# A change to a kernel

A Trainium2 kernel in raw Bass. Each change is traced through the code before it is run; then its result is given, and at the end why.

## The inputs

From the reference program:

~~~python
D_MODEL = 2048
BATCH = 1
SEQ = 256
DEPTH = 1
DEC_BATCH = 8
DEC_SEQ = 4
PAST_LEN = 1024
PAGE_SIZE = 128
D_MIX = D_MODEL
D_SSD = D_MIX // 2
SSD_HEAD_DIM = 64
SSD_HEADS = D_SSD // SSD_HEAD_DIM
SSD_GROUPS = 2
SSD_STATE = 128
SSD_CONV = 4
SSD_CHUNK = 128
CONV_DIM = D_SSD + 2 * SSD_GROUPS * SSD_STATE
D_ATT = D_MIX - D_SSD
ATT_HEAD_DIM = 128
ATT_HEADS = D_ATT // ATT_HEAD_DIM
Q_BLOCK = 128
SB_BIAS_INIT = -7.0
D_FF = 5632
FFN_CONV = 3
IN_DIM = D_SSD + CONV_DIM + SSD_HEADS + 3 * D_ATT
EPS = 1e-6
kernel_name = 'hybrid_ssd_stickbreak_convffn_step'
~~~

The reference program's inputs, by name, type and shape:

~~~text
x_prompt: float32 [1, 256, 2048]
x_sample: float32 [8, 4, 2048]
c_prompt: float32 [1, 2048]
c_sample: float32 [8, 2048]
cache_k: float32 [1, 80, 128, 8, 128]
cache_v: float32 [1, 80, 128, 8, 128]
page_table: int32 [8, 8]
state_ssm: float32 [1, 8, 16, 64, 128]
state_conv: float32 [1, 8, 3, 1536]
state_ffn_conv: float32 [1, 8, 2, 11264]
w_ada: float32 [1, 2048, 12288]
b_ada: float32 [1, 12288]
g_pre_mix: float32 [1, 2048]
g_post_mix: float32 [1, 2048]
g_pre_ffn: float32 [1, 2048]
g_post_ffn: float32 [1, 2048]
w_in: float32 [1, 2048, 5648]
conv_w: float32 [1, 4, 1536]
conv_b: float32 [1, 1536]
dt_bias: float32 [1, 16]
a_log: float32 [1, 16]
d_skip: float32 [1, 16]
g_ssd_norm: float32 [1, 1024]
sb_bias: float32 [1, 8]
w_out: float32 [1, 2048, 2048]
w_ffn_in: float32 [1, 2048, 11264]
ffn_conv_w: float32 [1, 3, 11264]
ffn_conv_b: float32 [1, 11264]
w_ffn_out: float32 [1, 5632, 2048]
~~~

## The kernel

This version passes the check below. Parts that the changes do not touch are left out, as marked.

~~~python
from contextlib import ExitStack
import concourse.bass as bass
from concourse import mybir
F32 = mybir.dt.float32
F32R = mybir.dt.float32r
I32 = mybir.dt.int32
ALU = mybir.AluOpType
ACT = mybir.ActivationFunctionType
ds = bass.ds
P = 128
SSD_CHUNK = 128
KCONV = 4
# ... lines 13 to 23 left out
        self.eng, self.sem, self.base, self.n = eng, sem, 0, 0
# ... lines 25 to 31 left out
    def link(self, ins):
        self.mark(ins)
        self.settle()
    def enter(self, i, first, per):
        self.outer, self.per = self.value(), per
# ... lines 37 to 58 left out
def hybrid_step(nc, x_prompt, x_sample, c_prompt, c_sample, cache_k, cache_v, page_table, state_ssm, state_conv,
# ... lines 60 to 63 left out
    _, SEQ, DM = x_prompt.shape
    NB, LS, _ = x_sample.shape
    TS = NB * LS
# ... lines 67 to 69 left out
    _, _, HS, PD, NS = state_ssm.shape
    DSSD = HS * PD
    SC = DSSD // P
    CD = conv_w.shape[2]
    XC = CD // P
    G = (CD - DSSD) // (2 * NS)
    GCH = SC // G
    _, NPOOL, PAGE, HA, DH = cache_k.shape
# ... lines 78 to 87 left out
    COL_DT = DSSD + CD
# ... lines 89 to 111 left out
    assert NT == 2 and TS == 32 and SEQ == 256 and PD == 64 and NS == P and DH == P and PAGE == P
    assert ZX_GROUPS == 5 and QKV_GROUPS == 6 and KC == 16 and FC % MC == 0 and G == 2 and NPG == 8
    ctx = ExitStack()
    with ctx:
        BASE = -(-nc.sbuf_base // 32) * 32
        at = lambda name, shape, off, dt=F32: nc.alloc_sbuf_tensor_at(name, shape, dt, offset=BASE + off)
        CH = T * 4
        UNIT = QC * GC * 4
        WREG = RING * UNIT
# ... lines 121 to 137 left out
        ident = keep("ident", [P, P])
# ... lines 139 to 159 left out
        D = cur[0]
# ... lines 161 to 174 left out
        hf = at("hf", [P, QC, T], D + 91648)
        wdt = at("wdt", [P, KC, HS], D + 87552)
        arow = at("arow", [P, GC], D + 89600)
        dtraw = at("dtraw", [HS, T], D + 99840)
        pages = at("pages", [P, PLACES, HA, DH], D)
        kstage = at("kstage", [P, NT + 1, DATT], 0)
        vtok = at("vtok", [P, NT + 1, DATT], D + 87552)
        kt_a, kt_b = (at(n, [P, 2, HA, P], off) for n, off in (("kt_a", WREG), ("kt_b", 22528)))
        oT = at("oT", [P, AC, T], WREG + 8192)
        pz = [at(f"pz{k}", [P, 3 * P], D + 78336 + 1536 * k) for k in range(2)]
        pa = [at(f"pa{k}", [P, 3 * P], D + 84480 + 1536 * k) for k in range(2)]
        psp = [at(f"psp{k}", [P, 3 * P], D + 33792 + 1536 * k) for k in range(2)]
        pw = [at(f"pw{k}", [P, 3 * P], D + 81408 + 1536 * k) for k in range(2)]
        o_new = at("o_new", [P, HA, TS], WREG + 25088)
        dz, da, dsp = (at(n, [P, NPG, HA, LS], WREG + 26624 + 1024 * i) for i, n in enumerate(("dz", "da", "dsp")))
        dw = at("dw", [P, 2, NPG, HA, LS], WREG + 18432)
        ccol = at("ccol", [P, 3, 27, 4], WREG + 26624)
        cout = at("cout", [27 * 4, 3, P], WREG + 26624 + 1536)
        zrow = at("zrow", [P, 2, P], WREG + 17408)
        later_pages = at("later_pages", [P, NPG, HA, LS], WREG + 21504)
        qmask = at("qmask", [P, HA * (HQ + LS)], WREG + 22528)
        orow = at("orow", [P, 2, P], D + 32768)
        sp_new = at("sp_new", [TS, HA, TS], WREG + 30848)
        xc = at("xc", [P, XC, T], D)
        xraw = at("xraw", [P, XC, T], 0)
        ctmp = at("ctmp", [P, XC, TS], 13824)
        dtT, dA_T, t1, t2, t3 = (at(n, [HS, T], 15360 + CH * i) for i, n in enumerate(("dtT", "dA_T", "t1", "t2", "t3")))
        xdt_tok = at("xdt_tok", [P, NT + 1, DSSD], D + 87552)
        xde_s = at("xde_s", [TS, DSSD], D + 26112)
        B_tok = at("B_tok", [P, NT + 1, G, NS], D + 33792)
        yoff_s = at("yoff_s", [P, SC, TS], D + 32256)
        xde = at("xde", [P, 3, DSSD], D + 46080)
# ... lines 207 to 216 stand in the diff
        hnew = at("hnew", [P, 2, SC, NS], WREG)
        eaE = at("eaE", [P, SC, P + TS], WREG + 8192)
        cbm = at("cbm", [P, G, T], WREG + 28800)
        dec, sco = ([at(f"{n}{k}", [P, 2, NT, P], off) for k, off in enumerate(o)]
                    for n, o in (("dec", (D + 22016, D + 24064)), ("sco", (WREG + 20224, WREG + 22528))))
        h1T = at("h1T", [P, DSSD], D + 46080)
        acT = at("acT", [HS, T], WREG + 31104)
        bm_s = at("bm_s", [TS, G, NS], D + 30208)
        ytmp = at("ytmp", [P, SC, P], WREG + 15616)
        rg = at("rg", [P, G, T], D + 55296)
        sq1 = at("sq1", [P, SC, T], D + 46080)
        yhi = at("yhi", [P, SC, T], D, F32R)
        ylo = at("ylo", [P, SC, T], D + SC * CH, F32R)
        mT = at("mT", [P, KC, T], D + 16 * CH)
        sq2 = at("sq2", [P, KC, T], D + 32 * CH)
        h2f = at("h2f", [P, KC, T], D + 48 * CH)
        h2hi = at("h2hi", [P, KC, T], D, F32R)
        h2lo = at("h2lo", [P, KC, T], D + 16 * CH, F32R)
        fT = at("fT", [P, KC, T], D + 32 * CH)
        UP = SEQ + KFFN - 1 + NB * (LS + KFFN - 1)
        ghi = at("ghi", [P, MC, T], D + 55296, F32R)
        glo = at("glo", [P, MC, T], D + 59904, F32R)
        fw = at("fw", [P, 4, 2, MC], D + 64512)
        ug = at("ug", [P, MC, UP], D + 73728)
        uv = at("uv", [P, MC, UP], D + 78624)
        cg = at("cg", [P, MC, UP], D + 83520)
        cv = at("cv", [P, MC, UP], D + 88416)
        pcol = at("pcol", [P, 2 * FC, 2], D + 93312)
        gt = at("gt", [P, MC, T], D + 94016)
        x2tok = at("x2tok", [P, NT + 1, DM], D)
        fcomp = at("fcomp", [P, 11, P], D + 24576)
        FREE = ring.slot[len(ring.slot) - RING - 1]
# ... lines 249 to 257 left out
        ps = ctx.enter_context(nc.psum_tensor("ps", [P, 8, 512], F32))
        def sem(name):
            return ctx.enter_context(nc.semaphore(name))
        raw_full = [sem(f"raw_full{j}") for j in range(DEPTHS[0])]
        hi_ready, lo_ready, w_used = sem("hi_ready"), sem("lo_ready"), sem("w_used")
        pair_full, pair_act, pair_dve = sem("pair_full"), sem("pair_act"), sem("pair_dve")
        ada_row, fold_full, mod_ready = sem("ada_row"), sem("fold_full"), sem("mod_ready")
        in_c, in_vec, in_ctx, in_x, in_misc = (sem(n) for n in ("in_c", "in_vec", "in_ctx", "in_x", "in_misc"))
        consts = sem("consts")
        pool_c, act_c, dve_c = sem("pool_c"), sem("act_c"), sem("dve_c")
        rows_T = sem("rows_T")
        rows_out, ctx_out = sem("rows_out"), sem("ctx_out")
        x_T, x_out = sem("x_T"), sem("x_out")
        c_ready = sem("c_ready")
        sq_ready, sum_ready, root_ready = sem("sq_ready"), sem("sum_ready"), sem("root_ready")
        xr_ready, hp_ready, hs_ready = sem("xr_ready"), sem("hp_ready"), sem("hs_ready")
        h_hi, h_lo = sem("h_hi"), sem("h_lo")
        dt_full, dt_out = sem("dt_full"), sem("dt_out")
        tok_full, ktok_out, vtok_out, tok_dma = sem("tok_full"), sem("ktok_out"), sem("vtok_out"), sem("tok_dma")
        ccol_ready, ccol_T, ccol_out, ccol_dma = sem("ccol_ready"), sem("ccol_T"), sem("ccol_out"), sem("ccol_dma")
        z_full, z_e, z_sp, tail_full, w_e, w_ready, o_full, o_out = (
            sem(n) for n in ("z_full", "z_e", "z_sp", "tail_full", "w_e", "w_ready", "o_full", "o_out"))
        z_na = sem("z_na")
        w_d = sem("w_d")
        page_full = [sem(f"page_full{j}") for j in range(PLACES)]
        kT_full, kT_act, kT_dve = sem("kT_full"), sem("kT_act"), sem("kT_dve")
        zrow_out, z_T, dn_suffix, orow_out, o_T = (sem(n) for n in ("zrow_out", "z_T", "dn_suffix", "orow_out", "o_T"))
        qb_ready, page_scored, page_summed = sem("qb_ready"), sem("page_scored"), sem("page_summed")
        dn_na, dn_e, dn_sp, dtail_full, dn_d, dn_w, do_out = (
            sem(n) for n in ("dn_na", "dn_e", "dn_sp", "dtail_full", "dn_d", "dn_w", "do_out"))
        ov_hi, ov_lo = sem("ov_hi"), sem("ov_lo")
        conv_done, silu_done = sem("conv_done"), sem("silu_done")
# ... lines 290 to 296 stand in the diff
        y_hi, y_lo = sem("y_hi"), sem("y_lo")
        x2_ready = sem("x2_ready")
        f_u, f_c, f_s, f_gt, f_hi, f_lo, f_ctx, f_col = (
            sem(n) for n in ("f_u", "f_c", "f_s", "f_gt", "f_hi", "f_lo", "f_ctx", "f_col"))
        out_dma = sem("out_dma")
        tile_full, tile_summed = sem("tile_full"), sem("tile_summed")
        gf_prompt, gf_sample, gf_T, gf_out = (sem(n) for n in ("gf_prompt", "gf_sample", "gf_T", "gf_out"))
        y_ready, y_dma = sem("y_ready"), sem("y_dma")
        fc_o = sem("fc_o")
        (dt_na, dt_act, dA_full, dA_ready, ac_full, ac_out, ac_exp, eaE_made,
         acE_full, xdt_full, xdt_out, B_full, bh_out, cbm_made, xde_made, yo_full, yo_out,
         z_silu, y_gated, ysq_ready, y_normed, f_add) = (
            sem(n) for n in ("dt_na", "dt_act", "dA_full", "dA_ready", "ac_full", "ac_out",
                             "ac_exp", "eaE_made", "acE_full", "xdt_full", "xdt_out", "B_full",
                             "bh_out", "cbm_made", "xde_made", "yo_full", "yo_out",
                             "z_silu", "y_gated", "ysq_ready", "y_normed", "f_add"))
        ysrow_out, ys_T_full = sem("ysrow_out"), sem("ys_T_full")
        ssm_dma, g1_ready, m_gained = sem("ssm_dma"), sem("g1_ready"), sem("m_gained")
        w_ada_v, w_in_v, w_out_v, w_fi_v, w_fo_v = w_ada[0], w_in[0], w_out[0], w_ffn_in[0], w_ffn_out[0]
        SH1, SC1, G1, SH2, SC2, G2 = (k * KC for k in range(6))
        V_PRE_MIX, V_POST_MIX = (0, MODC), (0, MODC + KC)
        V_PRE_FFN, V_POST_FFN = (1, 0), (1, KC)
        V_CW, V_CB, V_GS = 2 * KC, 2 * KC + KCONV * XC, 2 * KC + (KCONV + 1) * XC
        NPAGES = NB * NPG
        LAG = 13
        LAST_SLOT = NPAGES + LAG + 2
        PAGE_ORDER = [(kind, n - lag) for n in range(NPAGES + LAG) for kind, lag in (("k", 0), ("v", LAG)) if 0 <= n - lag < NPAGES]
        PAGE_PLACE = [(n if n < PLACES else n % 4) if kind == "k" else 4 + n % 4 for kind, n in PAGE_ORDER]
        OWN_BLOCK, FIRST_HEAD, EVERY = 2, 14, 6
        def place_of(kind, n):
            i = PAGE_ORDER.index((kind, n))
            return PAGE_PLACE[i], 16 * PAGE_PLACE[:i + 1].count(PAGE_PLACE[i])
# ... lines 329 to 381 left out
        def _(sp):
            pos = Place()
            def load(src):
                u = pos.u
                if ring.free[u]:
                    sp.wait_ge(w_used, ring.free[u])
                sp.dma_start(landed_at(u), src).then_inc(raw_full[ring.slot[u]], 16)
# ... lines 389 to 398 left out
                if kind == "a":
                    ada()
                else:
                    q, g = product_of(pos.g)
                    load(rows(w_in_v, q, g * GC if g < ZX_GROUPS else COL_Q + (g - ZX_GROUPS) * GC))
                    pos.g += 1
            sp.wait_ge(w_used, BEFORE_OUT)
            sp.wait_ge(in_misc, 16 * 6)
            for i, (kind, n) in enumerate(PAGE_ORDER):
                place = PAGE_PLACE[i]
                if place in PAGE_PLACE[:i]:
                    old, last = PAGE_ORDER[max(j for j in range(i) if PAGE_PLACE[j] == place)]
                    if old == "k":
                        sp.wait_ge(kT_full, 2 * (last + 1))
                    else:
                        sp.wait_ge(page_summed, last + 1)
                pg = sp.value_load(ptab[0:1, n:n + 1], min_val=0, max_val=NPOOL - 1)
                cache = cache_k if kind == "k" else cache_v
                sp.dma_start(pages[:, place], cache[0][ds(pg, 1)].rearrange("o k h d -> (o k) h d"))\
                    .then_inc(page_full[place], 16)
            sp.wait_ge(page_summed, NPAGES - 2)
            sp.wait_ge(tok_dma, 16 * 6)
            def mixing(kinds):
                for kind in kinds:
                    if kind == "a":
                        ada()
                    else:
                        q, g = product_of(pos.g)
                        load(rows(w_out_v, q, g * GC))
                        pos.g += 1
            for b in range(NB):
                if b == 2:
# ... lines 431 to 440 stand in the diff
            def fo(r):
                for n in range(RING):
                    load(w_fo_v[r * GC:(r + 1) * GC, n * GC:(n + 1) * GC].rearrange("(q p) n -> p q n", p=P))
            def round_(r, out):
                for s in range(2):
                    for j in range(RING):
                        load(rows(w_fi_v, j, r * GC + s * DFF))
                if out:
                    fo(r - 1)
            for r in range(FC // MC):
                round_(r, r > 0)
            fo(FC // MC - 1)
            for n in range(2 * NT + 2):
                t, late = divmod(n, 2)
                cols = slice(DM - GC, DM) if late else slice(0, DM - GC)
                sp.wait_ge(y_ready, n + 1)
                if t < NT:
                    sp.dma_start(y_prompt[0, t * P:(t + 1) * P, cols], x2tok[:, t, cols]).then_inc(y_dma, 16)
                else:
                    sp.dma_start(y_sample.rearrange("b t d -> (b t) d")[:, cols], x2tok[0:TS, t, cols]).then_inc(y_dma, 16)
            sp.wait_ge(y_dma, 16 * (2 * NT + 2))
        @block.gpsimd
        def _(pool):
            c = Count(pool, pool_c)
            ge, fill = ALU.is_ge, 0.0
            pool.memset(cs[:], 0.0).then_inc(consts, 1)
            for m, v in ((ident, 0.0), (fourth, 0.0), (ones, 1.0), (incl, 1.0), (later, 1.0), (cmask, 1.0), (sel, 1.0), (incl_s, 1.0),
                         (later_s, 1.0), (before_s, 1.0), (seq_of, 1.0)):
                c.mark(pool.memset(m[:], v))
            c.settle()
            def keep_where(m, pattern, base, cm):
                c.mark(pool.affine_select(out=m, in_=m, compare_op=ge, fill=fill, base=base, pattern=pattern,
                                          channel_multiplier=cm))
            c.mark(pool.affine_select(out=ident[:], in_=ident[:], compare_op=ALU.not_equal, fill=1.0, base=0,
# ... lines 475 to 483 left out
            keep_where(sel[:], [[P, SC], [1, P]], 0, -PD)
# ... lines 485 to 489 left out
            keep_where(sel[:], [[-P, SC], [-1, P]], PD - 1, PD)
# ... lines 491 to 543 left out
            pool.dma_start(ssm_prompt[0, 0].rearrange("(c a) d n -> (a d) c n", a=P // PD), hnew[:, 1]).then_inc(ssm_dma, 16)
            for b in range(NB):
                pool.wait_ge(hn_out, b + 1)
                pool.dma_start(ssm_sample[0, b].rearrange("(c a) d n -> (a d) c n", a=P // PD), hnew[:, b % 2])\
# ... lines 548 to 586 left out
        def _(pe):
            pos = Place()
            mm = nc.tensor.matmul
            def tr(out, in_, k):
                return nc.tensor.transpose(out, in_, ident[0:k, 0:k])
# ... lines 592 to 663 left out
            for k in range(KC):
                i = tr(ps[:, 1, 256 + k * NSEQ:256 + (k + 1) * NSEQ], crow[:, k * P:(k + 1) * P], NSEQ)
# ... lines 666 to 682 left out
            for k in range(KC):
                i = tr(ps[:, 0, k * TS:(k + 1) * TS], xrow[0:TS, NT, k * P:(k + 1) * P], TS)
            i.then_inc(x_T, 1)
            for n in range(4 * NT):
# ... lines 687 to 692 left out
                for m in range(4):
                    c0 = (g * 4 + m) * P
                    i = tr(ps[:, bank, m * P:(m + 1) * P], xrow[:, t, c0:c0 + P], P)
# ... lines 696 to 698 left out
            for n in range(2):
                k = P if n == 0 else 2 * KC + (KCONV + 1) * XC + SC
                i = tr(ps[:, 2, n * P:n * P + k], vrow[0:k, n, :], k)
# ... lines 702 to 723 left out
            for n in range(3):
                i = tr(ps[:, 3, n * 96:(n + 1) * 96], srow[0:96, n, :], 96)
            for n in range(4):
                i = tr(ps[:, 4, n * P:n * P + 2 * FC], vrow[0:2 * FC, 2 + n, :], 2 * FC)
            for n in range(11):
                i = tr(ps[:, (5, 6, 1)[n // 4], (n % 4) * P:(n % 4 + 1) * P], frow[:, n, :], P)
# ... lines 730 to 743 left out
            for n in range(2 * (NT + 1)):
# ... lines 745 to 748 left out
                for h in range(HA):
                    i = tr(ps[0:w, 2 * (n % 4) + h // 4, (h % 4) * P:(h % 4 + 1) * P],
# ... lines 751 to 754 left out
            for c in range(3):
                i = tr(ps[0:108, 4, c * P:(c + 1) * P], ccol[:, c].rearrange("p r g -> p (r g)"), P)
# ... lines 757 to 771 left out
            def tail(k):
                pe.wait_ge(z_sp, k + 1)
                o, sp = ps[:, 6], psp[k % 2]
# ... lines 775 to 777 left out
                else:
                    mm(o[:, 0:3 * P], later[:], sp[:], start=True, stop=True)
                    i = mm(o[:, P:2 * P], ones[:], sp[:, 2 * P:3 * P], start=False, stop=True, skip_group_check=True)
# ... lines 781 to 798 left out
            def page_T(n):
# ... lines 800 to 805 left out
                for half in range(2):
                    if 2 * n + half >= 3:
                        pe.wait_ge(*keys_out[2 * n + half - 3])
                    for j in range(4):
                        i = tr(ps[:, keys_bank(n, half), j * P:(j + 1) * P], pages[:, place, 4 * half + j, :], P)
# ... lines 811 to 824 left out
            def scores_T(f):
# ... lines 826 to 828 left out
                tr(ps[:, 3, (f % 2) * P:(f % 2 + 1) * P], zrow[:, f % 2, :], P).then_inc(z_T, 1)
# ... lines 830 to 852 left out
            def sums_T(b, n):
# ... lines 854 to 857 left out
                for half in range(2):
                    i = tr(ps[:, 5, half * P:(half + 1) * P], orow[:, half, :], P)
                i.then_inc(o_T, 1)
            def step_rows():
                pe.wait_ge(zrow_out, NPAGES // 4)
                pe.wait_ge(dt_na, 2)
                for t in range(NT + 1):
                    w = P if t < NT else TS
                    tr(ps[0:w, 2, t * HS:(t + 1) * HS], dA_T[:, t * P:t * P + w], HS)
                    i = tr(ps[0:w, 2, P + t * HS:P + (t + 1) * HS], dtT[:, t * P:t * P + w], HS)
# ... lines 868 to 878 left out
            def x_rows(t):
# ... lines 880 to 886 left out
                for c in range(SC):
                    i = tr(ps[0:w, bank + c // 4, (c % 4) * P:(c % 4 + 1) * P], xc[:, c, t * P:t * P + w], P)
                i.then_inc(xdt_full, 1)
            def b_times_c():
                pe.wait_ge(dn_d, NB)
                pe.wait_ge(ac_exp, 1)
                for g in range(G):
                    for t in range(NT + 1):
                        w = P if t < NT else TS
                        i = mm(ps[0:w, 3 - g, t * P:t * P + w], xc[:, SC + g, t * P:t * P + w],
                               xc[:, SC + G + g, t * P:t * P + w], start=True, stop=True)
                i.then_inc(B_full, 1)
            def b_rows():
                pe.wait_ge(xdt_out, 2)
                for t in range(NT + 1):
                    w = P if t < NT else TS
                    for g in range(G):
                        i = tr(ps[0:w, 6 + t // 2, (t % 2) * G * NS + g * NS:(t % 2) * G * NS + (g + 1) * NS],
# ... lines 905 to 944 left out
            def first_state():
                pe.wait_ge(bh_out, 1)
                pe.wait_ge(xde_made, 1)
                for g in range(G):
                    i = mm(ps[:, 6 + g, :], B_tok[:, 0, g, :], xde[:, 0, g * GCH * P:(g + 1) * GCH * P], start=True, stop=True)
# ... lines 950 to 965 left out
            def y_diag(c):
# ... lines 967 to 969 left out
                for t in range(NT):
                    for a in range(2):
                        h = 2 * c + a
                        i = mm(ps[a * PD:(a + 1) * PD, 2 + c % 2, t * P:(t + 1) * P], xdt_tok[:, t, h * PD:(h + 1) * PD],
                               sco[c % 2][:, a, t, :], start=True, stop=True)
                i.then_inc(yd_full, 1)
            def y_samples():
                pe.wait_ge(sco_ready, 5)
                for c in range(SC):
                    for a in range(2):
                        h = 2 * c + a
                        i = mm(ps[a * PD:(a + 1) * PD, 1, c * TS:(c + 1) * TS], xdt_tok[0:TS, NT, h * PD:(h + 1) * PD],
                               sco_s[:, h, :], start=True, stop=True)
                i.then_inc(yd_full, 1)
            decay_sums(0)
            decay_sums(1)
            sample_sums()
            first_state()
            for c in range(SC):
                if c + 2 < SC:
                    decay_sums(c + 2)
                y_diag(c)
                if c == 1:
                    decays_of(6, range(0, 3))
                    decays_of(7, range(3, 6))
                if c == 3:
                    pe.wait_ge(eaE_made, 1)
                    decays_of(6, range(6, SC))
            y_samples()
            pe.wait_ge(eaE_made, 3)
            for c in range(SC):
                i = mm(ps[:, 4 + c // 4, (c % 4) * P:(c % 4 + 1) * P], h1T[:, c * P:(c + 1) * P],
                       xc[:, SC + G + c // GCH, P:2 * P], start=True, stop=True)
            i.then_inc(yo_full, 1)
            for c in range(SC):
                o = ps[:, 6 + c // 4, (c % 4) * P:(c % 4 + 1) * P]
                mm(o, xde[:, 1, c * P:(c + 1) * P], B_tok[:, 0, c // GCH, :], start=True, stop=False)
                i = mm(o, xde[:, 2, c * P:(c + 1) * P], B_tok[:, 1, c // GCH, :], start=False, stop=True)
            i.then_inc(yo_full, 1)
# ... lines 1009 to 1019 stand in the diff
                pe.wait_ge(bm_ready, b + 2)
                if b:
                    pe.wait_ge(hn_out, b)
                for c in range(SC):
                    i = mm(ps[:, 2 + c // 4, (c % 4) * P:(c % 4 + 1) * P], xde_s[:, c * P:(c + 1) * P],
                           bm_s[:, c // GCH, :], start=True, stop=True)
                i.then_inc(hn_full, 1)
                if b + 1 < NB:
# ... lines 1028 to 1039 stand in the diff
            for kind in OUTPUT:
                if kind == "a":
                    if pos.ada == FIRST + MIXER.count("a"):
                        pe.wait_ge(root_ready, 1 + G)
                    ada()
                else:
                    n = pos.g - QUARTERS * PROJ_GROUPS
                    if n == 2 * OUT_GROUPS:
                        pe.wait_ge(y_lo, 1)
                    product(lambda k: (yhi[:, k, :], ylo[:, k, :]) if k < SC else (ohi[:, k - SC, :], olo[:, k - SC, :]))
                    if n == 0:
                        pe.wait_ge(ysq_ready, 1)
                        for g in range(G):
                            sums(sq1, range(g * GCH, (g + 1) * GCH), 6 + g)
            fold()
            pe.wait_ge(pair_dve, ALL_DVE)
            norm_sums(sq2)
            norm_sums(sq2)
            def by_rows(bank0, xs, first, last):
                u, g = pos.u, pos.g
                low, high = low_of(u), high_of(g)
                pe.wait_ge(lo_ready, g + 1)
                for q in range(QC):
                    if q % 2 == 0:
                        pe.wait_ge(h_lo, 4 + q // 2 + 1)
                    xh, xl = xs(q)
                    for m in range(MC):
                        o, cols = ps[:, bank0 + m, 0:T], slice(m * P, (m + 1) * P)
                        mm(o, high[:, q, cols], xh, start=(q == 0), stop=False)
                        mm(o, high[:, q, cols], xl, start=False, stop=False)
                        i = mm(o, low[:, q, cols], xh, start=False, stop=False)
                i.then_inc(w_used, 1)
# ... lines 1072 to 1120 left out
            def x2_rows(n):
# ... lines 1122 to 1125 left out
                for m in range(4):
                    i = tr(ps[0:w, 3 + n % 2, m * P:(m + 1) * P], xT[:, 4 * g + m, t * P:t * P + w], P)
                i.then_inc(x_T, 1)
            def gf_rows(k):
# ... lines 1130 to 1133 left out
                for t in range(NT + 1):
                    w = P if t < NT else TS
                    i = tr(ps[0:w, 5 + t, (k % 4) * P:(k % 4 + 1) * P], gf[:, k % 4, t * P:t * P + w], P)
                i.then_inc(gf_T, 1)
            def conv_rows():
                pe.wait_ge(f_col, 2 * ROUNDS + 1)
                pe.wait_ge(f_add, ADDED)
                for n in range(11):
                    i = tr(ps[:, 5 + n // 4, (n % 4) * P:(n % 4 + 1) * P], fcomp[:, n, :], P)
                i.then_inc(rows_T, 1)
                for r in range(2):
                    i = tr(ps[0:2 * FC, 4, r * P:(r + 1) * P], pcol[:, :, r], P)
# ... lines 1146 to 1167 left out
        def _(act):
# ... lines 1169 to 1197 left out
            def modulate(f, hi_, shift, part):
# ... lines 1199 to 1208 left out
                fn(hi_[:, p % 2] if f is h_quarter else hi_[:, part], f, ACT.Copy).then_inc(h_hi, 1)
                modulated[0] = n
            def hi():
# ... lines 1212 to 1218 left out
                fn(high_of(g), landed_at(u), ACT.Copy).then_inc(hi_ready, 1)
                pos.g += 1
            for g in range(4):
                act.wait_ge(x_T, g + 2)
                fn(xT[:, 4 * g:4 * g + 4, 0:P], ps[:, 1 + g, :].rearrange("p (m w) -> p m w", m=4), ACT.Copy).then_inc(x_out, 1)
# ... lines 1224 to 1231 left out
            for half in range(2):
                i = fn(ctxT[:].rearrange("p (g c) r -> p c r g", c=11)[:, 4 * half:4 * half + 4],
                       ps[:, 5 + half, :].rearrange("p (c r g) -> p c r g", c=4, g=8), ACT.Copy)
            i.then_inc(ctx_out, 1)
            def from_psum(dst, n, i):
# ... lines 1237 to 1241 left out
                fn(dst, ps[:, 2 * (p % 3):2 * (p % 3) + 2, 0:T], ACT.Copy).then_inc(pair_act, 1)
# ... lines 1243 to 1257 left out
            for t in range(NT + 1):
# ... lines 1259 to 1261 left out
                fn(kstage[0:w, t].rearrange("p (b x) -> p b x", b=2), ps[0:w, 2 * (n % 4):2 * (n % 4) + 2, :], ACT.Copy)\
                    .then_inc(ktok_out, 1)
            act.wait_ge(ccol_T, 1)
            fn(cout[:], ps[0:108, 4, 0:3 * P].rearrange("p (c f) -> p c f", c=3), ACT.Copy).then_inc(ccol_out, 1)
# ... lines 1266 to 1277 left out
            def attended(k):
                act.wait_ge(o_full, k + 1)
                dst = o_new[:].rearrange("p h t -> p (h t)") if k == 0 else oT[:, k - 1, 0:SEQ]
                fn(dst, ps[:, 5, 0:SEQ], ACT.Copy).then_inc(o_out, 1)
            def k_half(n, half):
# ... lines 1283 to 1285 left out
                fn(keys_of(n)[:, 4 * half:4 * half + 4, :], ps[:, keys_bank(n, half), :].rearrange("p (h x) -> p h x", h=4), ACT.Copy)\
# ... lines 1287 to 1305 left out
            def rows_of_scores(f):
# ... lines 1307 to 1309 left out
                fn(zrow[:, f % 2, :], ps[:, 2, 0:P], ACT.Copy).then_inc(zrow_out, 1)
            def rows_of_sums(b):
# ... lines 1312 to 1314 left out
                fn(orow[:].rearrange("p b x -> p (b x)"), ps[:, 4, 0:2 * P], ACT.Copy).then_inc(orow_out, 1)
            for n in range(LAST_SLOT):
# ... lines 1317 to 1347 left out
                if n == NPAGES + 8:
                    act.wait_ge(B_full, 2)
                    fn(B_tok[:, 0:2], ps[:, 6, :].rearrange("p (t g n) -> p t g n", t=2, g=G), ACT.Copy)
                    fn(B_tok[0:TS, 2], ps[0:TS, 7, 0:G * NS].rearrange("p (g n) -> p g n", g=G), ACT.Copy).then_inc(bh_out, 1)
                    act.wait_ge(o_out, HA + 1)
                    fn(ohi[:, :, 0:SEQ], oT[:, :, 0:SEQ], ACT.Copy).then_inc(ov_hi, 1)
            act.wait_ge(do_out, NB)
            fn(ohi[:, :, SEQ:T], oT[:, :, SEQ:T], ACT.Copy).then_inc(ov_hi, 1)
            def decays_out(k, bank, chunks):
                act.wait_ge(acE_full, k)
                fn(eaE[:, chunks, :], ps[:, bank, 0:(chunks.stop - chunks.start) * (P + TS)].rearrange("p (c x) -> p c x", x=P + TS),
                   ACT.Exp).then_inc(eaE_made, 1)
            for k in range(SC):
                act.wait_ge(seg_full, k + 1 + (k >= 2))
                if k >= 2:
                    act.wait_ge(sco_ready, k - 1 + (k >= 6))
                fn(dec[k % 2][:].rearrange("p a t i -> p (a t i)"), ps[:, 4 * (k % 2), :], ACT.Exp).then_inc(dec_ready, 1)
                if k == 1:
                    act.wait_ge(seg_full, 3)
                    fn(sco_s[:].rearrange("p h i -> p (h i)"), ps[0:TS, 1, :], ACT.Exp).then_inc(dec_ready, 1)
                    act.wait_ge(yo_full, 1)
                    fn(h1T[:].rearrange("p (g x) -> p g x", g=G), ps[:, 6:8, :], ACT.Copy).then_inc(bh_out, 1)
                if k == 3:
                    act.wait_ge(ov_lo, 2)
                    decays_out(1, 6, slice(0, 3))
                    decays_out(2, 7, slice(3, 6))
                if k == 5:
                    decays_out(3, 6, slice(6, SC))
            fn(proj[:, ZP:ZP + SC, :], proj[:, ZP:ZP + SC, :], ACT.Silu).then_inc(z_silu, 1)
            for b in range(NB):
                act.wait_ge(h0T_full, b + 1)
                if b >= 2:
                    act.wait_ge(ys_full, b - 1)
                fn(h0T[b % 2][:].rearrange("p (b x) -> p b x", b=2), ps[:, 0:2, :], ACT.Copy).then_inc(h0T_out, 1)
                if b in (1, 3):
# ... lines 1383 to 1389 stand in the diff
                for g in range(G):
                    root(6 + g, rg[:, g], GCH * P)
            def high_y():
                act.wait_ge(y_normed, 1)
                for k in range(SC):
                    i = fn(yhi[:, k, :], yT[:, k, :], ACT.Copy, scale=vecT[:, 1, V_GS + k:V_GS + k + 1])
                i.then_inc(y_hi, 1)
            def branch_part(p):
                square(sq2, mT, parts=(p,))
                act.wait_ge(g1_ready, 1)
                act.wait_ge(sq_ready, 4 + p + 1)
                for k in range(4 * p, 4 * p + 4):
                    i = fn(mT[:, k, 0:SEQ], mT[:, k, 0:SEQ], ACT.Copy, scale=gainT[:, k, 0:1])
                i.then_inc(m_gained, 1)
            for n in range(QUARTERS * PROJ_GROUPS, QUARTERS * (PROJ_GROUPS + OUT_GROUPS)):
                q, g = product_of(n)
                if q == 2:
                    for i in range(2):
                        from_psum(mT[:, MC * g + 2 * i:MC * g + 2 * i + 2, :], n, i)
                if pos.g < QUARTERS * (PROJ_GROUPS + OUT_GROUPS):
                    hi()
                if n == QUARTERS * PROJ_GROUPS:
                    roots()
                if n == QUARTERS * PROJ_GROUPS + 1:
                    high_y()
                if q == 1 and g:
                    act.wait_ge(*evacuated(2 * n - 1))
                    branch_part(g - 1)
            act.wait_ge(pair_dve, ALL_DVE)
            branch_part(3)
            hi()
            root(4, rT[:], 32 * DM, 2)
# ... lines 1422 to 1428 left out
            def high_g(r):
# ... lines 1430 to 1432 left out
                fn(ghi[:], gt[:], ACT.Copy).then_inc(f_hi, 1)
            def out_of_psum(r, s):
# ... lines 1435 to 1438 left out
                fn(u[:, :, 2:2 + SEQ], ps[:, 4 * s:4 * s + 4, 0:SEQ], ACT.Copy)
                fn(u[:, :, SEQ + 2:UP].rearrange("p m (b t) -> p m b t", b=NB)[:, :, :, 2:2 + LS],
                   ps[:, 4 * s:4 * s + 4, SEQ:T].rearrange("p m (b t) -> p m b t", b=NB), ACT.Copy).then_inc(f_u, 1)
# ... lines 1442 to 1470 left out
            fn(ghi2[:], gt[:], ACT.Copy).then_inc(f_hi, 1)
# ... lines 1472 to 1474 left out
            def rows_of_x2(n):
# ... lines 1476 to 1478 left out
                fn(x2tok[0:w, t, g * GC:(g + 1) * GC], ps[0:w, 3 + n % 2, :], ACT.Copy).then_inc(x_out, 1)
            def tile(k):
# ... lines 1481 to 1486 left out
                fn(gf[:, k % 4, 0:SEQ], fT[:, k, 0:SEQ], ACT.Copy, scale=gainT[:, k, 0:1]).then_inc(gf_prompt, 1)
            def rows_of_gf(g):
                act.wait_ge(gf_T, 4 * g + 4)
                fn(gtok[:, 1, g * GC:(g + 1) * GC], ps[:, 6, :], ACT.Copy).then_inc(gf_out, 1)
            for j in range(KC):
                if j == 1:
                    act.wait_ge(rows_T, 5)
                    fn(fstage[:, 0:8].rearrange("p (b c) f -> p b (c f)", b=2), ps[:, 5:7, :], ACT.Copy)
                    fn(fstage[:, 8:11].rearrange("p c f -> p (c f)"), ps[:, 7, 0:3 * P], ACT.Copy).then_inc(fc_o, 1)
                    fn(fpstage[:].rearrange("p r f -> p (r f)"), ps[0:2 * FC, 4, 0:2 * P], ACT.Copy).then_inc(fc_o, 1)
                if j == 4:
# ... lines 1498 to 1500 left out
                    fn(high_of(pos.g), landed_at(u), ACT.Copy).then_inc(hi_ready, 1)
# ... lines 1502 to 1511 left out
        def _(dve):
            pos = Place()
            c = Count(dve, dve_c)
            tt, ts, stt, cp = dve.tensor_tensor, dve.tensor_scalar, dve.scalar_tensor_tensor, dve.tensor_copy
# ... lines 1516 to 1553 left out
            def gain(scale, g, plus):
                vec = vecT[:, g[0], g[1]:g[1] + KC].unsqueeze(2).to_broadcast([P, KC, NSEQ])
                return stt(gainT[:], modT[:, scale:scale + KC, :], plus, vec, ADD, MUL)
            def per_seq(m, chunks=KC):
                return m[:, :, 1:NSEQ].unsqueeze(3).to_broadcast([P, chunks, NB, LS])
            def quarter(p, meanwhile=lambda: None):
# ... lines 1560 to 1562 left out
                c.link(stt(gainT[:, part], modT[:, SC1 + 4 * p:SC1 + 4 * p + 4, :], 1.0, vec, ADD, MUL))
# ... lines 1564 to 1687 left out
            def z_of(k):
# ... lines 1689 to 1698 left out
                stt(a, z, -1.0, z, MUL, MIN).then_inc(z_na, 1)
            def softplus(k):
                z, sp = extent(pz[k % 2], k), extent(psp[k % 2], k)
                dve.wait_ge(z_e, k + 1)
                c.link(stt(sp, z, 0.0, extent(pa[k % 2], k), MAX, ADD))
                c.link(tt(z, z, sp, SUB))
                if k == 0:
                    tt(sp_new[:], h_t(sp), mask_s, MUL).then_inc(z_sp, 1)
                else:
                    tt(edges(sp), edges(sp), edges(cmask[:]), MUL).then_inc(z_sp, 1)
# ... lines 1709 to 1727 left out
            def dt_raw():
                c.link(ts(t1[:], dtraw[:], dtb[:], None, ADD))
                stt(t2[:], t1[:], -1.0, t1[:], MUL, MIN).then_inc(dt_na, 1)
            def dt_soft(part):
# ... lines 1732 to 1746 left out
                c.link(stt(dtT[:], t1[:], 0.0, dtT[:], MAX, ADD))
                ts(dA_T[:], dtT[:], nega[:], None, MUL).then_inc(dt_na, 1)
            def conv_prompt_part(xs):
# ... lines 1750 to 1752 left out
                for d in range(1, KCONV):
                    for x in xs:
                        i = stt(xraw[:, x, d:SEQ], proj[:, XP + x, 0:SEQ - d], cw(KCONV - 1 - d, x), xraw[:, x, d:SEQ], MUL, ADD)
# ... lines 1756 to 1778 left out
            def softplus_pages(b):
                dve.wait_ge(dn_e, b + 1)
                stt(flat(dsp), flat(dz), 0.0, flat(da), MAX, ADD).then_inc(dn_sp, 1)
# ... lines 1782 to 1788 left out
            def scored(b):
# ... lines 1790 to 1792 left out
                c.link(stt(flat(dz), ps[:, 3, 0:NPG * HQ], SCALE, flat(zbias), MUL, ADD))
                stt(flat(da), flat(dz), -1.0, flat(dz), MUL, MIN).then_inc(dn_na, 1)
# ... lines 1795 to 1798 left out
            heads = lambda a: a.rearrange("p (h d) -> p h d", d=PD)
            def state_inputs():
                dve.wait_ge(dA_ready, 1)
                for t in range(NT + 1):
                    w, bank = P if t < NT else TS, (0, 6, 0)[t]
                    dve.wait_ge(xdt_full, t + 1)
                    tt(heads(xdt_tok[0:w, t]), ps[0:w, bank:bank + 2, :].rearrange("p b (h d) -> p (b h) d", d=PD),
                       dt_tok[0:w, t, :].unsqueeze(2).to_broadcast([w, HS, PD]), MUL).then_inc(xdt_out, 1)
                dve.wait_ge(B_full, 1)
                for g in range(G):
# ... lines 1809 to 1818 left out
                for n, t in ((0, 0), (1, 0), (2, 1)):
                    i = tt(heads(xde[:, n]), heads(xdt_tok[:, t]), dend_tok[:, n, :].unsqueeze(2).to_broadcast([P, HS, PD]), MUL)
# ... lines 1821 to 1872 left out
            tt(heads(xde_s[:]), heads(xdt_tok[0:TS, NT]), dend_tok[0:TS, 3, :].unsqueeze(2).to_broadcast([TS, HS, PD]), MUL)\
                .then_inc(xde_made, 1)
            def weigh(k):
                dve.wait_ge(dec_ready, k + 1 + (k >= 2))
                if k >= 2:
                    dve.wait_ge(yd_full, k - 1)
                pair = lambda a: a.rearrange("p a t i -> p a (t i)")
                tt(pair(sco[k % 2][:]), pair(dec[k % 2][:]), cbm[:, k // GCH, 0:SEQ].unsqueeze(1).to_broadcast([P, 2, SEQ]), MUL)\
                    .then_inc(sco_ready, 1)
            def weigh_samples():
                dve.wait_ge(dec_ready, 3)
                groups = sco_s[:].rearrange("p (g h) i -> p g h i", g=G)
                tt(groups, groups, cbm[0:TS, :, SEQ:T].unsqueeze(2).to_broadcast([TS, G, HS // G, TS]), MUL).then_inc(sco_ready, 1)
            def diag_out(k):
                dve.wait_ge(yd_full, k + 1)
                stt(yT[:, k, 0:SEQ], xc[:, k, 0:SEQ], dskE[:, k:k + 1], ps[:, 2 + k % 2, 0:SEQ], MUL, ADD).then_inc(yd_out, 1)
# ... lines 1889 to 1893 left out
                if k:
                    diag_out(k - 1)
                if k == 3:
                    weigh_samples()
                if k == 4:
                    c.mark(tt(yT[:, :, SEQ:T], xc[:, 0:SC, SEQ:T], dskE[:].unsqueeze(2).to_broadcast([P, SC, TS]), MUL))
            diag_out(SC - 1)
            dve.wait_ge(yd_full, SC + 1)
            c.settle()
            tt(yT[:, :, SEQ:T], yT[:, :, SEQ:T], ps[:, 1, 0:SC * TS].rearrange("p (c x) -> p c x", c=SC), ADD).then_inc(yd_out, 1)
            dve.wait_ge(yd_out, SC + 1)
            dve.wait_ge(yo_full, 2)
            dve.wait_ge(eaE_made, 3)
            c.link(tt(ytmp[:], eaE[:, :, 0:P], ps[:, 4:6, :].rearrange("p b (c x) -> p (b c) x", c=4), MUL))
            tt(yT[:, :, P:2 * P], yT[:, :, P:2 * P], ytmp[:], ADD).then_inc(yo_out, 1)
            dve.wait_ge(yo_full, 3)
            cp(hnew[:, 1].rearrange("p (b c) n -> p b (c n)", b=2), ps[:, 6:8, :]).then_inc(yo_out, 1)
            c.link(dve.memset(c_own[:], 0.0))
            for b in range(NB):
                i = cp(c_own[:, b, :, b * LS:(b + 1) * LS], xc[:, SC + G:SC + 2 * G, SEQ + b * LS:SEQ + (b + 1) * LS])
            i.then_inc(bm_ready, 1)
            def mask_b(b):
                ts(bm_s[:].rearrange("p g n -> p (g n)"), B_tok[0:TS, NT].rearrange("p g n -> p (g n)"),
                   seq_of[:, b:b + 1], None, MUL).then_inc(bm_ready, 1)
            mask_b(0)
            for b in range(NB):
                dve.wait_ge(hn_full, b + 1)
                if b + 1 < NB:
                    mask_b(b + 1)
                if b == 1:
                    dve.wait_ge(ssm_dma, 16)
                if b >= 2:
# ... lines 1926 to 1932 stand in the diff
                    lo()
            dve.wait_ge(ys_T_full, 1)
            c.link(tt(yoff_s[:], eaE[:, :, P:P + TS], ps[:, 0, 0:SC * TS].rearrange("p (c x) -> p c x", c=SC), MUL))
            c.link(tt(yT[:, :, SEQ:T], yT[:, :, SEQ:T], yoff_s[:], ADD))
            dve.wait_ge(z_silu, 1)
            tt(yT[:], yT[:], proj[:, ZP:ZP + SC, :], MUL).then_inc(y_gated, 1)
            dve.wait_ge(y_gated, 1)
            for g in range(G):
                i = normed(yT[:, g * GCH:(g + 1) * GCH], yT[:, g * GCH:(g + 1) * GCH], rg[:, g], GCH)
            i.then_inc(y_normed, 1)
            def branch_samples(p):
                part = slice(4 * p, 4 * p + 4)
                dve.wait_ge(g1_ready, 1)
                dve.wait_ge(sq_ready, 4 + p + 1)
                c.mark(tt(smp(mT)[:, part], smp(mT)[:, part], per_seq(gainT)[:, part], MUL))
            def sums_of_rows(n):
                dve.wait_ge(sum_ready, n)
                cp(rT[:], ps[:, 5, 0:T]).then_inc(rows_out, 1)
            def low_y():
                dve.wait_ge(y_normed, 1)
                dve.wait_ge(y_hi, 1)
                for k in range(SC):
                    i = stt(ylo[:, k, :], yT[:, k, :], vecT[:, 1, V_GS + k:V_GS + k + 1], yhi[:, k, :].bitcast(F32), MUL, SUB)
                i.then_inc(y_lo, 1)
            n, a = QUARTERS * PROJ_GROUPS, FIRST + MIXER.count("a")
            for kind in OUTPUT:
                if kind == "a":
                    ada(a)
                    a += 1
                else:
                    q, g = product_of(n)
                    if n == QUARTERS * PROJ_GROUPS + 2 * OUT_GROUPS:
                        gain(G1, V_POST_MIX, 0.0).then_inc(g1_ready, 1)
                    if q != 2:
                        for i in range(2):
                            from_psum(mT[:, MC * g + 2 * i:MC * g + 2 * i + 2, :], n, i)
                    if pos.g < QUARTERS * (PROJ_GROUPS + OUT_GROUPS):
                        lo()
# ... lines 1971 to 1993 left out
            def conv(r, s):
# ... lines 1995 to 2001 left out
                for k in range(MC):
                    i = stt(o[:, k, 0:W], u[:, k, 1:1 + W], fw[:, 2, s, k:k + 1], o[:, k, 0:W], MUL, ADD)
                c.link(i)
                for k in range(MC):
                    i = stt(o[:, k, 0:W], u[:, k, 0:W], fw[:, 1, s, k:k + 1], o[:, k, 0:W], MUL, ADD)
# ... lines 2007 to 2094 left out
            for t in range(NT + 1):
# ... lines 2096 to 2098 left out
                stt(early, gtok[0:w, t, :], r, early, MUL, ADD).then_inc(y_ready, 1)
                stt(late, ps[0:w, 5 + t, :], r, late, MUL, ADD).then_inc(y_ready, 1)
_INS = ['x_prompt', 'x_sample', 'c_prompt', 'c_sample', 'cache_k', 'cache_v', 'page_table', 'state_ssm', 'state_conv',
# ... lines 2102 to 2122 left out
~~~

## The check

Each version is built for the chip and then run in the instruction-level simulator with its race detector on. The run must end, and the outputs must be finite and agree with the reference within bounds. A version can fail by a data race, a semaphore race, a deadlock, NaN or inf, wrong values, a read of memory that it has not written, or a refusal by the build. The simulator fills memory that was never written with NaN and refuses most reads of bytes that still belong to an earlier tile. The race detector takes semaphore waits and drains, with what follows from them, as order. Queue order serves between TensorE's matmuls and transposes, except in the row-tile case below; on another engine it does not order a compute instruction's write after an earlier compute instruction's read, whatever the distance. It also counts as data races, when nothing orders them, two engines on one PSUM bank and 32-partition quadrant, reads included; two matmuls from different row tiles of one tiling mode into one bank and quadrant; and two Pool instructions in which different Q7 cores both read or both write the same 16 partitions, the cores being counted from each operand's start partition. A wait on an engine's compute instruction covers its earlier compute instructions. Most reads of SBUF or PSUM bytes last written under another tensor's name are refused, padding included.

## Change 1, to the kernel above

~~~diff
--- before.py
+++ after.py
@@ -207,10 +207,10 @@
         yT = at("yT", [P, SC, T], D + 59904)
         ohi = at("ohi", [P, AC, T], D + 69120, F32R)
         olo = at("olo", [P, AC, T], D + 78336, F32R)
-        h0 = at("h0", [P, 2, SC, NS], D + 13824)
+        h0 = at("h0", [P, 3, SC, NS], D + 13824)
         h0T = [at(f"h0T{k}", [P, DSSD], off) for k, off in enumerate((D + 91648, D + 87552))]
         c_own = at("c_own", [P, NB, G, TS], WREG + 13312)
-        ysrow = at("ysrow", [TS, DSSD], D + 55296)
+        ysrow = at("ysrow", [G * TS, DSSD // G], D + 55296)
         steps = [at(f"steps{k}", [P, 2, NT, P], WREG + 2048 * k) for k in range(2)]
         steps_s = at("steps_s", [TS, HS, TS], WREG + 4096)
         sco_s = at("sco_s", [TS, HS, TS], WREG + 24576)
@@ -290,7 +290,7 @@
         g2 = sem("g2")
         seg_full, steps_ready, dec_ready, sco_ready, yd_full, yd_out = (
             sem(n) for n in ("seg_full", "steps_ready", "dec_ready", "sco_ready", "yd_full", "yd_out"))
-        h0_full = [sem(f"h0_full{j}") for j in range(2)]
+        h0_full = [sem(f"h0_full{j}") for j in range(3)]
         h0T_full, h0T_out, bm_ready, hn_full, hn_out, ys_full = (
             sem(n) for n in ("h0T_full", "h0T_out", "bm_ready", "hn_full", "hn_out", "ys_full"))
         hn_dma = [sem(f"hn_dma{j}") for j in range(2)]
@@ -431,10 +431,12 @@
                     sp.wait_ge(silu_done, 1)
                     sp.wait_ge(dA_full, 1)
                     mixing(OUTPUT[:EARLY])
-                if b >= 2:
-                    sp.wait_ge(hn_out, b - 1)
-                sp.dma_start(h0[:, b % 2], state_ssm[0, b].rearrange("(c a) d n -> (a d) c n", a=P // PD))\
-                    .then_inc(h0_full[b % 2], 16)
+                if b == 2:
+                    sp.wait_ge(yd_full, SC + 1)
+                if b >= 3:
+                    sp.wait_ge(hn_out, b - 2)
+                sp.dma_start(h0[:, b % 3], state_ssm[0, b].rearrange("(c a) d n -> (a d) c n", a=P // PD))\
+                    .then_inc(h0_full[b % 3], 16)
             for half in range(2):
                 sp.wait_ge(hn_dma[half], 16 * (NB // 2))
             mixing(OUTPUT[EARLY:])
@@ -1009,11 +1011,11 @@
             pe.wait_ge(yd_out, SC + 1)
             pe.wait_ge(yo_out, 2)
             def state_T(b):
-                pe.wait_ge(h0_full[b % 2], 16 * (b // 2 + 1))
+                pe.wait_ge(h0_full[b % 3], 16 * (b // 3 + 1))
                 if b:
                     pe.wait_ge(h0T_out, b)
                 for c in range(SC):
-                    i = tr(ps[:, c // 4, (c % 4) * P:(c % 4 + 1) * P], h0[:, b % 2, c, :], P)
+                    i = tr(ps[:, c // 4, (c % 4) * P:(c % 4 + 1) * P], h0[:, b % 3, c, :], P)
                 i.then_inc(h0T_full, 1)
             state_T(0)
             for b in range(NB):
@@ -1028,12 +1030,14 @@
                     state_T(b + 1)
                 pe.wait_ge(h0T_out, b + 1)
                 for g in range(G):
-                    i = mm(ps[0:TS, 4 + g, :], c_own[:, b, g, :], h0T[b % 2][:, g * GCH * P:(g + 1) * GCH * P],
+                    i = mm(ps[32 * g:32 * g + TS, 4 + g, :], c_own[:, b, g, :], h0T[b % 2][:, g * GCH * P:(g + 1) * GCH * P],
                            start=(b == 0), stop=(b == NB - 1), skip_group_check=True)
                 i.then_inc(ys_full, 1)
             pe.wait_ge(ysrow_out, 1)
             for c in range(SC):
-                i = mm(ps[:, 0, c * TS:(c + 1) * TS], ysrow[:, c * P:(c + 1) * P], ident[0:TS, 0:TS], start=True, stop=True)
+                g = c // GCH
+                i = mm(ps[:, 0, c * TS:(c + 1) * TS], ysrow[g * TS:(g + 1) * TS, (c % GCH) * P:(c % GCH + 1) * P],
+                       ident[g * TS:(g + 1) * TS, g * TS:(g + 1) * TS], start=True, stop=True)
             i.then_inc(ys_T_full, 1)
             pe.wait_ge(hn_out, NB)
             pe.wait_ge(ov_lo, 2)
@@ -1383,7 +1387,9 @@
                     act.wait_ge(yo_out, 1)
                     hi()
             act.wait_ge(ys_full, NB)
-            fn(ysrow[:].rearrange("p (g x) -> p g x", g=G), ps[0:TS, 4:6, :], ACT.Copy).then_inc(ysrow_out, 1)
+            for g in range(G):
+                i = fn(ysrow[g * TS:(g + 1) * TS, :], ps[g * TS:(g + 1) * TS, 4 + g, :], ACT.Copy)
+            i.then_inc(ysrow_out, 1)
             act.wait_ge(y_gated, 1)
             fn(sq1[:], yT[:], ACT.Square).then_inc(ysq_ready, 1)
             def roots():
@@ -1926,7 +1932,7 @@
                     dve.wait_ge(hn_dma[b % 2], 16 * (b // 2))
                 for k in range(SC):
                     last_token = P + b * LS + LS - 1
-                    i = stt(hnew[:, b % 2, k, :], h0[:, b % 2, k, :], eaE[:, k, last_token:last_token + 1],
+                    i = stt(hnew[:, b % 2, k, :], h0[:, b % 3, k, :], eaE[:, k, last_token:last_token + 1],
                             ps[:, 2 + k // 4, (k % 4) * P:(k % 4 + 1) * P], MUL, ADD)
                 i.then_inc(hn_out, 1)
                 if b in (2, 4):
~~~

### Trace

1. The hunks, in order.
- `h0` grows from `[P, 2, SC, NS]` to `[P, 3, SC, NS]` at `D + 13824`.
- `ysrow` changes from `[TS, DSSD]` to `[G * TS, DSSD // G]` at `D + 55296`.
- `h0_full` has three semaphores.
- Sync queue: a new wait `yd_full >= SC + 1` at `b == 2`; the reuse wait becomes `hn_out >= b - 2` for `b >= 3`; slot and semaphore index are `b % 3`.
- `state_T`: waits on `h0_full[b % 3]` for `16 * (b // 3 + 1)` and reads `h0[:, b % 3]`.
- The `c_own` matmuls write `ps[32 * g:32 * g + TS, 4 + g, :]`.
- The closing matmuls into `ps[:, 0, ...]` take `ysrow` and `ident` from partitions `g * TS`.
- ScalarE: one copy into `ysrow` becomes two, one per group, with the increment on the second.
- VectorE: the state update reads `h0[:, b % 3]`.

2. Constants. DSSD = 1024, SC = 8, NS = 128, G = 2, GCH = 4, TS = 32, NB = 8. T = 256 + 32 = 288, which agrees with `yT` running from 59904 to 69120 (8 × 288 × 4 = 9216 bytes).

3. Bytes of `h0`. One slot is 8 × 128 × 4 = 4096 bytes per partition. Slots 0 and 1 cover D+13824 to D+22016; slot 2 covers D+22016 to D+26112. `dec[0]` at D+22016 and `dec[1]` at D+24064 hold 2 × 2 × 128 × 4 = 2048 bytes each, so slot 2 lies exactly over both and ends where `xde_s` starts (D+26112). Other names over that range include `pages`, `yhi`, `mT` (D+18432 onward) and later tensors. No new space is claimed.

4. Does the load for b = 2 overwrite `dec` while it is live? ScalarE writes `dec[k % 2]`, and `weigh(k)` reads it on VectorE after `dec_ready` and increments `sco_ready`. `yd_full` gets 8 increments from `y_diag` and one from `y_samples`, so 9 = SC + 1 means TensorE finished `y_samples` and with it `y_diag(7)`. `y_diag(7)` reads `sco[1]`, written by `weigh(7)`; its wait stands in lines left out and is unchanged. Through that chain the last read and last write of `dec` precede `yd_full = 9`, and `sp.wait_ge(yd_full, SC + 1)` closes the suspicion. `yd_full` is incremented by TensorE alone and only counts up.

5. Earlier and later tenants of slot 2. `pages` was finished with before ScalarE's first write of `dec`, which precedes the new wait. `mT` is written by `from_psum` after products that follow `pe.wait_ge(hn_out, NB)`, and `hn_out = 8` covers every VectorE read of `h0`; TensorE's transposes of `h0` come earlier, ordered by `h0T_full` and `h0T_out`. `yhi` ends at D+9216 and `ylo` at D+18432, below slot 2. Each slot is written by its DMA under the name `h0` before any read.

6. Can the new wait deadlock? At `b == 2` the sync queue issues `mixing(OUTPUT[:EARLY])`, then waits for `yd_full = 9`. TensorE reaches `y_samples` before any `state_T`, and the chain through `seg_full`, `dec_ready`, `sco_ready` and `eaE_made` needs nothing that the sync queue issues later. The wait is met.

7. Ring of three. b = 0, 1, 2 fill slots 0, 1, 2 and `state_T` waits for 16 on each. b = 3 reuses slot 0 after `hn_out >= 1`, the update of b = 0, and `state_T(3)` waits for `h0_full[0] >= 32`. b = 5 uses slot 2 after `hn_out >= 3` and waits for 32. b = 7 uses slot 1 after `hn_out >= 5`, the update of b = 4, and waits for 48. The update of b follows `hn_full >= b + 1`, raised by matmuls that come after `state_T(b)` on TensorE, so both readers of the old contents are done. Is the increment to 32 ordered after TensorE's wait for 16? `state_T(0)` waits, then `hn_full`, then `hn_out`, then the DMA is issued. One DMA is in flight per semaphore. VectorE's read of slot `b % 3` inherits the `h0_full` wait through `hn_full`.

8. The `c_own` matmuls. The stationary operand `c_own[:, b, g, :]` is 128 × 32 and the moving operand has 512 columns. g = 0 writes partitions 0–31 of bank 4; g = 1 writes partitions 32–63 of bank 5. The output starts at 32, a legal column tile. Both operands start at partition 0 with 128 rows, so the row tile is the same. The two groups accumulate in different banks with `start=(b == 0)`, so neither clears the other's written-bits. Earlier readers of banks 4 and 5 are covered by `pe.wait_ge(yo_out, 2)`.

9. ScalarE copies. After `ys_full >= 8`, g = 0 copies `ps[0:32, 4, :]` to `ysrow[0:32, :]` and g = 1 copies `ps[32:64, 5, :]` to `ysrow[32:64, :]`, 512 floats each, all written in step 8. The destinations are disjoint, and the increment on the second copy covers the first. `ysrow` now takes 2048 bytes, D+55296 to D+57344, on 64 partitions. `rg` shares the address and is written in `roots()`, behind `y_gated`, which follows `ys_T_full`. That order holds.

10. The closing matmuls, values. For c = 0..3: `ysrow[0:32, c * 128:(c + 1) * 128]` against `ident[0:32, 0:32]`. For c = 4..7: `ysrow[32:64, (c - 4) * 128:...]` against `ident[32:64, 32:64]`, which is again a 32 × 32 identity. Both operands start at the same partition, 0 or 32. Chunk c lands in columns c × 32 to (c + 1) × 32 of bank 0 on all 128 partitions. The arithmetic equals the old version.

11. The closing matmuls, order. K = 32 and M = 128 for all eight, so they share one tiling mode. The Trainium skill, "TensorE: Matmul & The Clock Gate", states that the row of the tile position follows from where `lhsT` and `rhs` start in SBUF, and that matmuls in distinct row groups run concurrently. So c = 0..3 use row tile 0 and c = 4..7 use row tile 32. c = 3 writes `ps[:, 0, 96:128]` and c = 4 writes `ps[:, 0, 128:160]`: the same bank, all four quadrants. Is there a wait between them? The loop is printed whole: `pe.wait_ge(ysrow_out, 1)` stands before it and `i.then_inc(ys_T_full, 1)` after it, with no wait or drain inside. The Trainium skill, "PSUM — Partial Sum Buffer", states that different row tiles cannot access one bank at the same time, that software must synchronise them, and that disjoint columns do not avoid a collision. Before the change all eight matmuls started at partition 0 and queue order served. Now it does not serve between c = 3 and c = 4, and the check counts this pair as a data race.

12. Weighing. The slot ring, the overlap with `dec`, the semaphore counts and the values hold up in steps 3 to 10, and all new operands start at partition 0 or 32. The one fault is in step 11: matmuls from row tiles 0 and 32 write bank 0 with nothing ordering them, on every schedule. The forecast is a data race on PSUM bank 0 at the matmul for c = 4.

Verdict before the run: it fails with a data race (chance of passing: 5 in 100).

### Result

The version failed with a data race.

~~~text
PsumBankConflict: PSUM bank conflict (core 0): PE WRITE(ps) and the earlier PE WRITE(ps) both use PSUM bank 0, partitions 0-31, and nothing orders them: the earlier instruction is PE instruction #4614 and engine PE is only synchronized with PE instructions through #4610. PSUM collision: two Tensor Engine matmuls from different row tiles (stationary operands at SBUF partitions 0 and 32, tiling mode 32x128) write the same PSUM bank quadrant (partitions 0-127 and 0-127) without ordering. The PE array runs different row tiles of one tiling mode concurrently; on trn2 this is NRT error 1004 (PSUM_COLLISION) at 4 or more fp32 columns per matmul and silently wrong sums at 1-2 columns.
Prior Instruction I-8509 :  PE Matmult out=[dt.float32@ps_set+96:[[4096, 128], [1, 32]]] in=[dt.float32@ident_58_set:[[128, 32], [1, 32]], dt.float32@ysrow_141_set+384:[[512, 32], [1, 128]]] start_tensor_calc=True stop_tensor_calc=True tile_size=(32, 128) tile_position=(0, 0) 
Current Instruction I-8510 :  PE Matmult out=[dt.float32@ps_set+128:[[4096, 128], [1, 32]]] in=[dt.float32@ident_58_set+4128:[[128, 32], [1, 32]], dt.float32@ysrow_141_set+16384:[[512, 32], [1, 128]]] start_tensor_calc=True stop_tensor_calc=True tile_size=(32, 128) tile_position=(32, 0) 
~~~

## Trying a fix

Step 11 already found this fault. The earlier write at `ps` column 96 is the c = 3 matmul at tile position (0, 0); the current write at column 128 is c = 4 at (32, 0). A repair must supply a completion wait between the groups and let VectorE count both.

~~~diff
--- before.py
+++ after.py
@@ -1037,4 +1037,7 @@
             for c in range(SC):
                 g = c // GCH
+                if c == GCH:
+                    i.then_inc(ys_T_full, 1)
+                    pe.wait_ge(ys_T_full, 1)
                 i = mm(ps[:, 0, c * TS:(c + 1) * TS], ysrow[g * TS:(g + 1) * TS, (c % GCH) * P:(c % GCH + 1) * P],
                        ident[g * TS:(g + 1) * TS, g * TS:(g + 1) * TS], start=True, stop=True)
@@ -1938,5 +1941,5 @@
                 if b in (2, 4):
                     lo()
-            dve.wait_ge(ys_T_full, 1)
+            dve.wait_ge(ys_T_full, 2)
             c.link(tt(yoff_s[:], eaE[:, :, P:P + TS], ps[:, 0, 0:SC * TS].rearrange("p (c x) -> p c x", c=SC), MUL))
             c.link(tt(yT[:, :, SEQ:T], yT[:, :, SEQ:T], yoff_s[:], ADD))
~~~

The increment at `c == GCH` sits on the c = 3 matmul, and TensorE waits for it before c = 4, so the two row tiles no longer overlap in bank 0. The second increment is ordered after that wait, so the count is safe, and VectorE now waits for 2. No bank or byte is added. The remaining risks are a wait on `ys_T_full` in a left-out line and a second fault hidden behind the first; both look small. Chance of passing: 90 in 100.

The patched version passed the check.

The run confirms that completion order between c = 3 and c = 4 removes the race and that no second fault hid behind it; the patched version was not run on a chip. The patch cures the fault. The try says that a repair must supply a completion wait; that is too strict, since the rule also allows outputs in different banks. The patch gives up any overlap of the two row groups in the closing loop, which the change made possible, and keeps the rest of the change. The higher count in the VectorE wait was not tested alone.

## Why change 1 failed

Two matmuls from different row tiles of one tiling mode may not write one PSUM bank and quadrant unordered, disjoint columns included. The rule comes from the message and from the Trainium skill, "PSUM — Partial Sum Buffer". Before the change all eight closing matmuls started at partition 0, one row tile, where queue order served. By both sources a chip would be harmed too: 32 fp32 columns is above the 4 at which error 1004 is raised (not run on a chip).

The trace in hindsight. Step 11 decided it. Step 3 is false in listing `yhi` among the names over the range of slot 2: `yhi` ends at D+9216, as step 5 says, and slot 2 starts at D+22016. The forecast did not rest on it. Step 4 rested on the left-out wait in `y_diag`, steps 5 and 6 partly on left-out lines; the patched version keeps the three-slot ring and passed, which settles those doubts for the simulator.

To carry over. When a change moves the start partition of a matmul's operands with K below 128, list the row tile, the PSUM bank and the quadrants of each matmul that nothing else orders against the others. Two matmuls from different row tiles of one tiling mode need different banks, different quadrants or a completion order such as a wait between them; disjoint columns are not enough.
